# A change to a kernel

A Trainium2 kernel in raw Bass. Each change is traced through the code before it is run; then its result is given, and at the end why.

## The inputs

From the reference program:

~~~python
D_MODEL = 1024
BATCH = 1
SEQ = 256
DEPTH = 1
PLE_DIM = 256
D_POOL = 512
POOL_WINDOWS = (2, 4, 8, 16)
N_POOL_GROUPS = len(POOL_WINDOWS)
POOL_GROUP = D_POOL // N_POOL_GROUPS
D_ATTN = D_MODEL - D_POOL
N_HEADS = 8
HEAD_DIM = D_ATTN // N_HEADS
MOBA_BLOCK = 256
MOBA_TOPK = 3
Q_CHUNK = 32
NUM_BUCKETS = 32
MAX_DISTANCE = 128
D_FF = 2816
CONV_WIDTH = 3
EPS = 1e-6
D_IN = D_POOL + 3 * D_ATTN
DEPTH_2 = 2
N_MEM = 256
N_MIXERS = 3
HEAD_DIM_2 = 64
MIX_HEADS = 12
MIX_WIDTH = MIX_HEADS * HEAD_DIM_2
XA_HEADS = 4
XA_WIDTH = XA_HEADS * HEAD_DIM_2
OUT_IN = MIX_WIDTH + XA_WIDTH
ROPE_THETA = 500000.0
ROT_DIM = HEAD_DIM_2 // 4
LN_EPS = 1e-5
RMS_EPS = 1e-6
DEEPNORM_ALPHA = (2.0 * DEPTH_2) ** 0.25
DEEPNORM_BETA = (8.0 * DEPTH_2) ** -0.25
NSA_KV_HEADS = 4
NSA_GROUP = MIX_HEADS // NSA_KV_HEADS
NSA_KV_WIDTH = NSA_KV_HEADS * HEAD_DIM_2
CMP_LEN = 32
CMP_STRIDE = 16
CMP_HIDDEN = 128
SEL_BLOCK = 64
SEL_TOPK = 16
WINDOW = 512
NSA_QBLOCK = 32
MLA_Q_RANK = 256
def setup_inputs(seed=0):
    out = dict(first_inputs(seed))
    for name, value in second_inputs(seed + 1).items():
        if name != "x":
            out[name + "_2"] = value
    return out
def setup_inputs(seed=0):
    import zlib
    import numpy as np
    out = dict(_drawn_inputs(seed))
    spreads = {}
    factors = {'conv_b': 3.584,
     'nsa_cmp_pe_2': 6.227,
     'mla_q_norm_2': 8.0,
     'mla_kv_norm_2': 8.0,
     'moe_b_grp_2': 6.314,
     'moe_b_exp_2': 8.0}
    for name, (base, spread) in spreads.items():
        noise = np.random.default_rng([zlib.crc32(name.encode()), seed]).standard_normal(out[name].shape)
        drawn = base * np.exp(spread * noise) if base else spread * noise
        out[name] = __import__('jax').numpy.asarray(drawn.astype(out[name].dtype))
    for name, factor in factors.items():
        out[name] = (out[name] * factor).astype(out[name].dtype)
    return out
~~~

## The kernel

This version passes the check below. Parts that the changes do not touch are left out, as marked.

~~~python
from contextlib import ExitStack
import numpy as np
import concourse.bass as bass
from concourse import mybir
F32 = mybir.dt.float32
I32 = mybir.dt.int32
ALU = mybir.AluOpType
ACT = mybir.ActivationFunctionType
AX = mybir.AxisListType
T, D = 256, 1024
KC = 8
BIG = 1.0e30
DFF = 2816
NJ = DFF // 128
ALPHA = 4.0 ** 0.25
CAP = 64
NCMP = 15
TWO_PI_INV = float(np.float32(1.0 / (2.0 * np.pi)))
MAGIC = float(1.5 * 2.0 ** 23)
def two_pi_parts():
    parts, rest = [], 2.0 * np.pi
    for _ in range(4):
        m, e = np.frexp(rest)
        p = np.ldexp(np.floor(m * 512.0) / 512.0, e)
        parts.append(float(p))
        rest -= p
    return parts
def constants():
    ident = np.eye(128, dtype=np.float32)
    p = np.arange(128)[:, None]
    s = np.arange(256)[None, :]
    causal = np.where(s - 128 <= p, 0.0, BIG).astype(np.float32)
    j = np.arange(384)
    dist = 255 - j
    n = np.maximum(dist, 0)
    nf = np.maximum(n, 1).astype(np.float32)
    large = 16 + (np.log(nf / np.float32(16)) / np.float32(np.log(8.0)) * np.float32(16)).astype(np.int32)
    bucket = np.where(n < 16, n, np.minimum(large, 31))
    onehot = np.zeros((33, 384), np.float32)
    ok = dist >= 0
    onehot[bucket[ok], j[ok]] = -1.0
    onehot[32, ~ok] = BIG
    cnt = np.zeros((4, 16), np.float32)
    for g, w in enumerate((2, 4, 8, 16)):
        cnt[g] = np.float32(1.0) / np.minimum(np.arange(16) + 1, w).astype(np.float32)
    inv = np.concatenate([
        np.float32(500000.0) ** (-np.arange(0, 16, 2, dtype=np.float32) / np.float32(16)),
        np.float32(10000.0) ** (-np.arange(0, 32, 2, dtype=np.float32) / np.float32(32)),
    ]).astype(np.float32)
    end = np.arange(NCMP) * 16 + 31
    t = np.arange(256)
    cok = (end[None, :] <= t[:, None]).astype(np.float32).reshape(2, 128, NCMP).transpose(1, 0, 2)
    rank = np.array([4.0, 3.0, 2.0, 1.0], np.float32)
    row = np.concatenate([inv, cnt.reshape(-1), rank])
    row = np.broadcast_to(row, (128, row.size))
    return np.ascontiguousarray(np.concatenate(
        [ident, causal, np.ascontiguousarray(cok).reshape(128, 30), row, ident[::-1],
         (p < np.arange(128)[None, :]).astype(np.float32), np.ones((128, 128), np.float32),
         np.broadcast_to(np.arange(CAP, dtype=np.float32) - 1000.0, (128, CAP))], axis=1), np.float32), onehot
C_ID, C_MASK, C_COK, C_INV, C_CNT, C_RANK, C_FLIP, C_UP, C_ONE, C_IOTA = 0, 128, 384, 414, 438, 502, 506, 634, 762, 890
C_ALL = C_IOTA + CAP
class Queue:
    def __init__(self, sem, serial=False):
        self.sem, self.count, self.ops, self.seen = sem, 0, [], {}
        self.serial = serial
    def wait(self, *toks):
        for tok in toks:
            if tok is None:
                continue
            if isinstance(tok, list):
                self.wait(*tok)
                continue
            sem, n = tok
            if self.seen.get(sem.name, 0) < n:
                self.seen[sem.name] = n
                self.ops.append(("wait", sem, n))
    def do(self, fn, *toks, inc=True):
        self.wait(*toks)
        if self.serial and self.count:
            self.wait((self.sem, self.count))
        if not inc:
            self.ops.append(("op", fn, None, 0))
            return None
        self.count += 1
        self.ops.append(("op", fn, self.sem, 1))
        return (self.sem, self.count)
    def dma(self, fn, sem, *toks):
        self.wait(*toks)
        self.ops.append(("op", fn, sem, 16))
    def emit(self, eng, ops=None):
        for op in self.ops if ops is None else ops:
            if op[0] == "wait":
                eng.wait_ge(op[1], op[2])
            elif op[0] == "branch":
                n = eng.value_load(op[1], min_val=0, max_val=T)
                with eng.If(n <= CAP):
                    self.emit(eng, op[2])
                with eng.Else():
                    self.emit(eng, op[3])
            elif op[0] == "level":
# ... lines 101 to 108 left out
    def __init__(self, ap):
        self.ap, self.free = ap, []
        Place.made.append(self)
class Ring:
    def __init__(self, places):
        self.places, self.at = places, 0
    def take(self):
        p = self.places[self.at % len(self.places)]
        self.at += 1
        return p
def build(nc, ins, out, const, onehot, scratch):
    ctx = ExitStack()
    Place.made.clear()
    with ctx:
        def sb(name, shape, dt=F32):
            return ctx.enter_context(nc.sbuf_tensor(name, shape, dt))
        def sem(name):
            return ctx.enter_context(nc.semaphore(name))
        PE, V, S, G, SP = (Queue(sem(n)) for n in ("s_pe", "s_dve", "s_act", "s_pool", "s_sp"))
        G.serial = V.serial = S.serial = True
        banks = [Place(ctx.enter_context(nc.psum_tensor(f"ps{i}", [128, 512], F32))) for i in range(8)]
        work = Ring(banks[0:4])
        acc = banks[4:8]
        NSLOT = 5
# ... lines 133 to 139 left out
        def fetch(units):
            got = [stream(*u) for u in units]
            ahead.extend(got)
        def fork(count, tok, short, long):
# ... lines 144 to 165 left out
            join = []
            for k, q in enumerate(queues):
                two = [e[0][k] for e in ends]
                q.count = max(c for c, _, _ in two) + 1
                if q is SP:
                    q.count -= 1
                else:
                    for c, _, ops in two:
                        ops.append(("level", q.count - c))
                    join.append((q.sem, q.count))
                q.seen = {n: min(two[0][1][n], two[1][1][n]) for n in two[0][1] if n in two[1][1]}
                q.ops = start[k][2] + [("branch", count, two[0][2], two[1][2])]
            for p in Place.made:
                p.free = list(join)
            return join
        def stream(*parts):
            if ahead:
                return ahead.pop(0)
            sl = wring.take()
            for dst, src in parts:
                SP.dma(lambda e, d=dst(sl.ap), s=src: e.dma_start(d, s), sl.sem, sl.free)
                sl.n += 16
            sl.free = []
            return sl, (sl.sem, sl.n)
        def cols(w, kc, n0, n):
            return (lambda a: a[:, 0:kc * n].rearrange("p (c n) -> p c n", c=kc),
                    w[:, n0:n0 + n].rearrange("(c p) n -> p c n", p=128))
        def wview(sl, kc, n):
            return sl.ap[:, 0:kc * n].rearrange("p (c n) -> p c n", c=kc)
        x = sb("x", [128, 2, D])
        hT = sb("hT", [128, KC, T])
        yT = sb("yT", [128, KC, T])
        z = sb("z", [128, 2, D])
        cst = sb("cst", [128, C_ALL])
        colv = sb("colv", [128, 112])
        gains = [Place(sb(f"gain{i}", [128, D])) for i in range(2)]
        for i, g in enumerate(gains):
            g.sem, g.n = sem(f"s_g{i}"), 0
        arena = sb("arena", [128, 12360])
        Lb = Ring([Place(sb(f"L{i}", [128, 512])) for i in range(2)])
        Pb = Ring([Place(sb(f"P{i}", [128, 512])) for i in range(3)])
        Tb = Ring([Place(sb(f"PT{i}", [128, 512])) for i in range(3)])
        small = sb("small", [128, 1600])
        mkT = sb("mkT", [128, 2, 2, T])
        mv = sb("mv", [128, 2, 2, T])
        wge = sb("wge", [128, 2, KC, 20])
        bge = sb("bge", [128, 2, 20])
        w2c = sb("w2c", [128, 2, 64])
        ident = cst[:, C_ID:C_ID + 128]
        mask = cst[:, C_MASK:C_MASK + 256]
        cok = cst[:, C_COK:C_COK + 30].rearrange("p (t n) -> p t n", t=2)
        sm_at = [0]
        def sm(n):
            a = small[:, sm_at[0]:sm_at[0] + n]
            sm_at[0] += n
            return a
        ar_at = [0]
        def ar(n):
            a = arena[:, ar_at[0]:ar_at[0] + n]
            ar_at[0] += n
            assert ar_at[0] <= 12360
            return a
        G_MIX, G_FFN, PSC, QN, KN, CW, CB = 0, 8, 16, 20, 22, 23, 89
        s_x, s_cst, s_mem, s_small = sem("s_x"), sem("s_cst"), sem("s_mem"), sem("s_small")
        s_early, s_bias, s_out = sem("s_early"), sem("s_bias"), sem("s_out")
        ar_at[0] = 0
        mem = ar(2 * D).rearrange("p (t d) -> p t d", t=2)
        memT = ar(KC * T).rearrange("p (c t) -> p c t", c=KC)
        rows = ar(128)
        relx = ar(8)
# ... lines 236 to 255 left out
        NROWS = at
# ... lines 257 to 284 left out
        def gain(i, row):
            g = gains[i]
            SP.dma(lambda e, a=g.ap, r=row: e.dma_start(a[:, :], r.partition_broadcast(128)), g.sem, g.free)
            g.n += 16
            g.free = []
            return g, (g.sem, g.n)
        half_pow = sm(8)
        k_pow = G.do(lambda e: e.memset(half_pow, -0.5))
        def rsqrt(dst, src, eps, scale, tok):
            a = V.do(lambda e: e.tensor_scalar(dst, src, scale, eps, ALU.mult, ALU.add), tok)
            n = src.shape[-1]
            return G.do(lambda e: e.tensor_tensor(dst, dst, half_pow[:, 0:n], ALU.pow), a, k_pow)
# ... lines 297 to 299 left out
        flip = [0]
        def evac(dst, src, tok, scale=None, eng=None):
            if eng is None:
                flip[0] ^= 1
                eng = "S" if flip[0] else "V"
            if eng == "S":
                if scale is None:
                    return S.do(lambda e: e.copy(dst, src), tok)
                return S.do(lambda e: e.mul(dst, src, scale), tok)
            if scale is None:
                return V.do(lambda e: e.tensor_copy(dst, src), tok)
            return V.do(lambda e: e.tensor_scalar(dst, src, scale, None, ALU.mult), tok)
        def turn(src, dst, tok, gcol=None, dfree=()):
# ... lines 313 to 331 left out
        def rms_turn(src, tok, gcol, dst, dfree=()):
            for t in range(2):
                a = S.do(lambda e, t=t: e.activation(z[:, t, :], src[:, t, :], ACT.Square,
                                                     accum_out=sq[:, t:t + 1]), tok)
            r = rsqrt(rstd[:, 0:2], sq[:, 0:2], 1e-6, 1.0 / D, a)
            for t in range(2):
                k = V.do(lambda e, t=t: e.tensor_scalar(z[:, t, :], src[:, t, :], rstd[:, t:t + 1], None, ALU.mult), r)
            return turn(z, dst, k, gcol, dfree)
        def lin_tok(lT, ltok, kcs, w, n0, n, use):
            sl, wt = stream(cols(w, kcs, n0, n))
            wv = wview(sl, kcs, n)
            for t in range(2):
                bk = work.take()
                PE.wait(ltok, bk.free, wt)
                for k in range(kcs):
                    d = PE.do(lambda e, b=bk.ap, k=k, t=t: e.matmul(
# ... lines 348 to 352 left out
        def lin_feat(lT, ltok, kcs, w, n0, n, use):
            sl, wt = stream(cols(w, kcs, n0, n))
            wv = wview(sl, kcs, n)
            for c in range(n // 256):
                bk = work.take()
                PE.wait(ltok, bk.free, wt)
                for q in range(2):
                    for k in range(kcs):
# ... lines 361 to 366 left out
        def out_proj(lT, ltok, w, use):
            for hf in range(2):
                d = lin_tok(lT, ltok, KC, w, hf * 512, 512, lambda t, b, tok, hf=hf: use(t, hf, b, tok))
            return d
        def rms_add(g, gtok, ytoks, ss):
            a = V.do(lambda e: e.tensor_reduce(sq[:, 4:6], ss, AX.X, ALU.add), ytoks)
            r = rsqrt(rstd[:, 2:4], sq[:, 4:6], 1e-6, 1.0 / D, a)
            res = []
            for t in range(2):
                k = V.do(lambda e, t=t: e.scalar_tensor_tensor(
                    z[:, t, :], z[:, t, :], rstd[:, 2 + t:3 + t], g.ap[:, :], ALU.mult, ALU.mult), r, gtok)
                k2 = G.do(lambda e, t=t: e.tensor_tensor(x[:, t, :], x[:, t, :], z[:, t, :], ALU.add), k)
                res.append(k2)
            g.free = [k]
            return res
        ss4 = sm(4).rearrange("p (t h) -> p t h", t=2)
        def keep_sq(t, hf, b, tok):
            a = V.do(lambda e: e.tensor_copy(z[:, t, hf * 512:hf * 512 + 512], b[:, :]), tok)
            jk = Lb.take()
            k = S.do(lambda e: e.activation(jk.ap[:, :], z[:, t, hf * 512:hf * 512 + 512], ACT.Square,
                                            accum_out=ss4[:, t, hf:hf + 1]), a, jk.free)
            jk.free = [k]
            return k
        st = sm(24).rearrange("p (t h s) -> p t h s", t=2, h=2)
        mvv = sm(4).rearrange("p (t s) -> p t s", t=2)
        def add_stats(t, hf, b, tok):
            a = V.do(lambda e: e.scalar_tensor_tensor(
                z[:, t, hf * 512:hf * 512 + 512], x[:, t, hf * 512:hf * 512 + 512], ALPHA, b[:, :],
                ALU.mult, ALU.add), tok)
            V.do(lambda e: e.bn_stats(st[:, t, hf, :], z[:, t, hf * 512:hf * 512 + 512]), a)
            return a
# ... lines 398 to 490 left out
        def pair_jobs(heads, make):
            jobs = []
            for h in range(heads):
                for t in range(2):
                    j = make(h, t)
                    j.update(t=t, half=h % 2, pair=h // 2, first=(h % 2 == 0 and t == 0), last=(h % 2 == 1 and t == 1))
                    jobs.append(j)
            return jobs
        def msk(t):
            return (mask[:, 128:256], 128) if t == 0 else (mask[:, 0:256], 256)
        bk = work.take()
# ... lines 502 to 504 left out
        bk.free = [T_col]
# ... lines 506 to 529 left out
        T_trig = S.do(lambda e: e.activation(trig, trig, ACT.Sin), b1)
        def rope(x1, x2, k, lo, hi, heads, tmp, tok, p=128):
            n = hi - lo
            c, s = trig[0:p, 0, k, lo:hi], trig[0:p, 1, k, lo:hi]
# ... lines 534 to 544 left out
        bk = work.take()
# ... lines 546 to 548 left out
        bk.free = [k]
# ... lines 550 to 564 left out
        bk = work.take()
        d = PE.do(lambda e, b=bk.ap: e.transpose(b[:, 0:64], pes[0:64, :], ident[0:64, 0:64]), bk.free)
        T_peT = V.do(lambda e, b=bk.ap: e.tensor_copy(peT, b[:, 0:64]), d)
        bk.free = [T_peT]
# ... lines 569 to 575 left out
            def keep_k(c, b, tok, i=i):
                k = evac(mkT[:, i, :, :], b[:, :].rearrange("p (c t) -> p c t", c=2), tok)
                T_mk.append(k)
                return k
            def keep_v(t, b, tok, i=i):
                k = evac(mv[:, i, t, :], b[:, 0:256], tok)
                T_mk.append(k)
                return k
# ... lines 584 to 593 left out
        def keep(dst, key, scale=None):
            def use(c, b, tok):
                k = evac(dst[:, 2 * c:2 * c + 2, :], b[:, :].rearrange("p (c t) -> p c t", c=2), tok, scale)
                toks[key].append(k)
                return k
            return use
        lin_feat(hT, T_hT, KC, w_in, 512, 512, keep(qT, "q", -0.125))
        lin_feat(hT, T_hT, KC, w_in, 1024, 512, keep(kT, "k"))
        def keep_vt(t, b, tok):
            k = evac(vt[:, t, :], b[:, :], tok)
            toks["v"].append(k)
            return k
# ... lines 606 to 608 left out
        def moba(h, t):
            w = 128 * (t + 1)
            r, c = 64 * (h % 2), h // 2
            bt = btab[:, h, 128:256] if t == 0 else btab[:, h, :]
            return dict(S=[(qT[r:r + 64, c, t * 128:t * 128 + 128], kT[r:r + 64, c, 0:w], w, bt, None)],
                        v=[[vt[:, s, h * 64:h * 64 + 64] for s in range(2)]])
        def moba_out(p, b, tok):
            k = evac(yT[:, 4 + p, :], b[:, 0:256], tok)
            T_y.append(k)
            return k
# ... lines 619 to 641 left out
        def keep_y(t, hf, b, tok):
            k = keep_sq(t, hf, b, tok)
            yk.append(k)
            return k
# ... lines 646 to 648 left out
        ar_at[0] = 0
# ... lines 650 to 659 left out
        for u in range(NJ // 2):
# ... lines 661 to 666 left out
            for q in range(2):
                j = 2 * u + q
                bk = work.take()
                PE.wait(bk.free, wt, T_h2)
                for gv in range(2):
                    for k in range(KC):
# ... lines 673 to 690 left out
        bk = work.take()
# ... lines 692 to 696 left out
        bk.free = [T_pT]
        w_down = ins["w_down"][0]
        for u in range(6):
# ... lines 700 to 703 left out
            for c in range(n):
                j = 4 * u + c
                PE.wait(wt, T_f[j])
                if j == 0:
                    PE.wait(*[b.free for b in acc])
# ... lines 709 to 722 left out
        def keep_sg(t, hf, b, tok):
            k = S.do(lambda e: e.activation(sgm[:, t, hf * 512:hf * 512 + 512], b[:, :], ACT.Sigmoid), tok)
            return k
# ... lines 726 to 728 left out
        sl, wt = stream((lambda a: a[:, 0:2048].rearrange("p (c n) -> p c n", c=2),
                         ins["w_ple"][0].rearrange("(c p) n -> p c n", p=128)))
        wv = wview(sl, 2, 1024)
        for o in range(4):
            t, hf = o // 2, o % 2
            bk = work.take()
            PE.wait(bk.free, wt, T_pT)
            for k in range(2):
                d = PE.do(lambda e, b=bk.ap, k=k, t=t, hf=hf, wv=wv: e.matmul(
# ... lines 738 to 745 left out
        sl.free = [d]
        def cross(i, xqT, tok):
            def make(h, t):
                r, c = 64 * (h % 2), h // 2
                return dict(S=[(xqT[r:r + 64, c, t * 128:t * 128 + 128], mkT[r:r + 64, i, c, :], 256, None, None)],
                            v=[[mv[:, i, s, h * 64:h * 64 + 64] for s in range(2)]])
            def fin(p, b, tok2):
                k = evac(yT[:, 6 + p, :], b[:, 0:256], tok2)
                T_y.append(k)
                return k
            attention(pair_jobs(4, make), [*tok, *T_mk], fin)
        def turn_cols(src, c0, chunks, dst, tok, scale=None, step=128):
            res = []
            for c in range(0, chunks, 2):
# ... lines 760 to 784 left out
        def bc(a, n=4):
            return a.unsqueeze(2).broadcast_to([128, 2, n])
        def first_max(dst, src, mx, tok):
            a = V.do(lambda e: e.tensor_reduce(mx, src, AX.X, ALU.max), tok)
            a = V.do(lambda e: e.tensor_tensor(c4, src, bc(mx), ALU.is_equal), a)
            a = V.do(lambda e: e.tensor_tensor(c4, c4, rank, ALU.mult), a)
            a = V.do(lambda e: e.tensor_reduce(r2[4], c4, AX.X, ALU.max), a)
            return V.do(lambda e: e.tensor_tensor(dst, c4, bc(r2[4]), ALU.is_equal), a)
# ... lines 793 to 795 left out
        def moe(i, tok, after):
# ... lines 797 to 837 left out
            for col, rows_, l, t, first, last in ((0, 128, up, 0, True, True), (16, 128, one, 0, True, False),
                                                  (16, 128, up, 1, False, True), (32, 1, one[:, 0:1], 0, True, False),
                                                  (32, 1, one[:, 0:1], 1, False, True)):
                d = PE.do(lambda e, b=bk.ap, c=col, r=rows_, l=l, t=t, f=first, z_=last: e.matmul(
                    b[0:r, c:c + 16], l, pick[:, t, :, :].rearrange("p g j -> p (g j)"), start=f, stop=z_), inc=last)
            a = V.do(lambda e, b=bk.ap: e.tensor_reduce(most, b[0:1, 32:48], AX.X, ALU.max), d)
            T_most = V.do(lambda e: e.tensor_copy(most_i, most), a)
# ... lines 845 to 850 left out
            order.append(("d", 15))
            def unit(kind, ex):
                if kind == "d":
                    return [(lambda a: a[:, 0:4096].rearrange("p (c n) -> p c n", c=4),
                             ins["moe_w_down_2"][i, ex].rearrange("(c p) n -> p c n", p=128))]
                return [cols(ins["moe_w_gate_2" if kind == "g" else "moe_w_up_2"][i, ex], KC, 0, 512)]
            fetch([unit(*u) for u in order[:NSLOT]])
            todo = list(order)
            def weights(kind, ex):
                assert todo.pop(0) == (kind, ex)
                sl, wt = stream(*unit(kind, ex))
                return sl, wt, wview(sl, 4, 1024) if kind == "d" else wview(sl, KC, 512)
            def short():
                todo[:] = order
                ur, yb = Ring(banks[0:2]), banks[2:4]
                P4 = hT[:, :, :].rearrange("p c t -> p (c t)").rearrange("p (t e s) -> p t e s", t=2, e=16)
                Pg4 = z[:, :, :].rearrange("p t (e s) -> p t e s", e=16)
                kP = []
                for t in range(2):
                    io = cst[:, C_IOTA:C_IOTA + CAP].unsqueeze(1).broadcast_to([128, 16, CAP])
                    pt = pos[:, t * 16:t * 16 + 16].unsqueeze(2).broadcast_to([128, 16, CAP])
                    k = V.do(lambda e, t=t, io=io, pt=pt: e.tensor_tensor(P4[:, t], io, pt, ALU.is_equal), T_pos)
                    kP.append(k)
                for t in range(2):
                    gt = gate[:, t, :].unsqueeze(2).broadcast_to([128, 16, CAP])
                    kG = G.do(lambda e, t=t, gt=gt: e.tensor_tensor(Pg4[:, t], P4[:, t], gt, ALU.mult), kP)
                def gather(p):
                    xg = xgs.take()
                    ks = []
                    for hf in range(2):
                        bk = ur.take()
                        PE.wait(bk.free, kP)
                        for c in range(4):
                            for t in range(2):
                                d = PE.do(lambda e, b=bk.ap, c=c, t=t, kc=4 * hf + c: e.matmul(
                                    b[:, c * 128:c * 128 + 128], x[:, t, kc * 128:kc * 128 + 128],
                                    P4[:, t, 2 * p:2 * p + 2, :].rearrange("p e s -> p (e s)"),
                                    start=(t == 0), stop=(t == 1)), inc=(c == 3 and t == 1))
                        k = evac(xg.ap[:, hf * 512:hf * 512 + 512], bk.ap[:, :], [d, *xg.free])
                        bk.free = [k]
                        ks.append(k)
                    bk, bt = ur.take(), bts.take()
                    PE.wait(bk.free, kG)
                    for t in range(2):
                        d = PE.do(lambda e, b=bk.ap, t=t: e.transpose(
                            b[:, t * 128:t * 128 + 128], Pg4[:, t, 2 * p:2 * p + 2, :].rearrange("p e s -> p (e s)"),
                            ident), inc=(t == 1))
                    kb = evac(bt.ap, bk.ap[:, 0:256], [d, *bt.free])
                    bk.free = [kb]
                    return xg, ks, bt, kb
                def down(ex, hd, kh):
                    sl, wt, wv = weights("d", ex)
                    r = 64 * (ex % 2)
                    PE.wait(wt, kh)
                    if ex % 2 == 0:
                        PE.wait(yb[0].free, yb[1].free)
                    for hf in range(2):
                        for f in range(4):
                            d = PE.do(lambda e, hf=hf, f=f, r=r, wv=wv, hd=hd: e.matmul(
                                yb[hf].ap[r:r + 64, :], hd.ap[:, f * CAP:f * CAP + CAP], wv[:, f, hf * 512:hf * 512 + 512],
                                start=(f == 0), stop=(f == 3)), inc=(hf == 1 and f == 3))
                    sl.free, hd.free = [d], [d]
                    if ex % 2 == 0:
                        return None
                    ye = yes.take()
                    ks = []
                    for hf in range(2):
                        k = evac(ye.ap[:, hf * 512:hf * 512 + 512], yb[hf].ap[:, :], [d, *ye.free])
                        yb[hf].free = [k]
                        ks.append(k)
                    return ye, ks
                def scatter(p, ye, ky, bt, kb):
                    PE.wait(ky, kb)
                    if p == 0:
                        PE.wait(*[b.free for b in acc])
                    for o in range(4):
                        t, hf = o // 2, o % 2
                        d = PE.do(lambda e, o=o, t=t, hf=hf: e.matmul(
                            acc[o].ap[:, :], bt.ap[:, t * 128:t * 128 + 128], ye.ap[:, hf * 512:hf * 512 + 512],
                            start=(p == 0), stop=(p == 7)), inc=(o == 3))
                    ye.free, bt.free = [d], [d]
                got = {0: gather(0)}
                prev, back = None, None
                for ex in range(16):
                    p = ex // 2
                    xg, kx, bt, kb = got[p]
                    sg, gt_, wg = weights("g", ex)
                    su, ut_, wu = weights("u", ex)
                    bk, hd, tm = ur.take(), hds1.take(), tms1.take()
                    PE.wait(bk.free, kx)
                    for gv, wv, wt in ((0, wg, gt_), (1, wu, ut_)):
                        PE.wait(wt)
                        for f in range(4):
                            for k in range(KC):
                                c0 = k * 128 + (ex % 2) * CAP
                                d = PE.do(lambda e, b=bk.ap, gv=gv, f=f, k=k, wv=wv, c0=c0, xg=xg: e.matmul(
                                    b[:, (gv * 4 + f) * CAP:(gv * 4 + f) * CAP + CAP], wv[:, k, f * 128:f * 128 + 128],
                                    xg.ap[:, c0:c0 + CAP], start=(k == 0), stop=(k == KC - 1)),
                                    inc=(f == 3 and k == KC - 1))
                        (sg if gv == 0 else su).free = [d]
                    if ex % 2:
                        xg.free = [d]
                    a = S.do(lambda e, b=bk.ap, t=tm.ap: e.activation(t, b[:, 0:4 * CAP], ACT.Silu), d, tm.free)
                    a = V.do(lambda e, b=bk.ap, t=tm.ap, h=hd.ap: e.tensor_tensor(
                        h, t, b[:, 4 * CAP:8 * CAP], ALU.mult), a, hd.free)
                    tm.free, bk.free = [a], [a]
                    if ex % 2 and p + 1 < 8:
                        got[p + 1] = gather(p + 1)
                    if prev is not None:
                        y = down(*prev)
                        if back is not None:
                            scatter(*back)
                            back = None
                        if y is not None:
                            pp = prev[0] // 2
                            back = (pp, *y, *got[pp][2:4])
                    prev = (ex, hd, a)
                y = down(*prev)
                if back is not None:
                    scatter(*back)
                scatter(7, *y, *got[7][2:4])
                fetch(after)
            def long():
                todo[:] = order
                bk = work.take()
                PE.wait(bk.free)
                for t in range(2):
                    d = PE.do(lambda e, b=bk.ap, t=t: e.transpose(
                        b[0:16, t * 128:t * 128 + 128], gate[:, t, :], ident), inc=(t == 1))
                T_gT = V.do(lambda e, b=bk.ap: e.tensor_copy(gT[0:16, :], b[0:16, 0:256]), d)
                bk.free = [T_gT]
                def down(ex, hd, toks_h):
                    sl, wt, wv = weights("d", ex)
                    PE.wait(wt, *toks_h)
                    if ex == 0:
                        PE.wait(*[b.free for b in acc])
                    for f in range(4):
                        for o in range(4):
                            t, hf = o // 2, o % 2
                            d = PE.do(lambda e, o=o, t=t, hf=hf, f=f, wv=wv, hd=hd.ap: e.matmul(
                                acc[o].ap[:, :], hd[:, f * 256 + t * 128:f * 256 + t * 128 + 128],
                                wv[:, f, hf * 512:hf * 512 + 512], start=(ex == 0 and f == 0),
                                stop=(ex == 15 and f == 3)), inc=(f == 3 and o == 3))
                    sl.free = [d]
                    hd.free = [d]
                prev = None
                for ex in range(16):
                    hd = hds.take()
                    sg, gt_, wg = weights("g", ex)
                    su, ut_, wu = weights("u", ex)
                    bk = work.take()
                    d = PE.do(lambda e, b=bk.ap, ex=ex: e.matmul(
                        b[:, 0:256], ident[0:16, ex:ex + 1].broadcast_to([16, 128]), gT[0:16, :],
                        start=True, stop=True), bk.free, T_gT)
                    gbc = gbcs.take()
                    kb = S.do(lambda e, b=bk.ap, g=gbc.ap: e.copy(g, b[:, 0:256]), d, gbc.free)
                    bk.free = [kb]
                    toks_h = []
                    for f in range(4):
                        bk = work.take()
                        PE.wait(bk.free, gt_, ut_)
                        for gv, wv in ((0, wg), (1, wu)):
                            for k in range(KC):
                                d = PE.do(lambda e, b=bk.ap, gv=gv, wv=wv, k=k, f=f: e.matmul(
                                    b[:, gv * 256:gv * 256 + 256], wv[:, k, f * 128:f * 128 + 128], hT[:, k, :],
                                    start=(k == 0), stop=(k == KC - 1)), inc=(gv == 1 and k == KC - 1))
                        tm = tms.take()
                        a = S.do(lambda e, b=bk.ap, t=tm.ap: e.activation(t, b[:, 0:256], ACT.Silu), d, tm.free)
                        a = V.do(lambda e, b=bk.ap, t=tm.ap: e.tensor_tensor(t, t, b[:, 256:512], ALU.mult), a)
                        bk.free = [a]
                        k = G.do(lambda e, t=tm.ap, g=gbc.ap, h=hd.ap, f=f: e.tensor_tensor(
                            h[:, f * 256:f * 256 + 256], t, g, ALU.mult), a, kb, hd.free)
                        tm.free = [k]
                        toks_h.append(k)
                    gbc.free = [k]
                    sg.free = su.free = [d]
                    if prev is not None:
                        down(*prev)
                    prev = (ex, hd, toks_h)
                down(*prev)
                fetch(after)
# ... lines 1032 to 1041 left out
        ar_at[0] = 0
        NP = 2600
# ... lines 1044 to 1058 left out
            def keep_pj(t, b, tok, c=c, n=n):
                k = evac(pj[:, t, c * 512:c * 512 + n], b[:, 0:n], [tok, *T_ar])
                pv.append(k)
                return k
# ... lines 1063 to 1087 left out
        for kv in range(2):
# ... lines 1089 to 1092 left out
            b2 = [work.take(), work.take()]
            PE.wait(wt, T_kc, b2[0].free, b2[1].free)
            for l in range(32):
                for hf in range(2):
# ... lines 1097 to 1119 left out
        bk = work.take()
# ... lines 1121 to 1125 left out
        bk.free = [T_kcT]
        pc = [ar(180).rearrange("p (h n) -> p h n", h=12) for _ in range(2)]
# ... lines 1128 to 1160 left out
        for c in range(6):
            bk = work.take()
            PE.wait(bk.free, T_pc)
            for q in range(4):
                h, t = 2 * c + q // 2, q % 2
                d = PE.do(lambda e, b=bk.ap, q=q, h=h, t=t: e.transpose(
                    b[0:NCMP, q * 128:q * 128 + 128], pc[t][:, h, :], ident), inc=(q == 3))
            T_PcT = evac(PcT2[c][0:NCMP, :, :],
                         bk.ap[0:NCMP, :].rearrange("p (h t) -> p h t", h=2), d)
            bk.free = [T_PcT]
            pv.append(T_PcT)
        def nsa(h, t):
            mk, w = msk(t)
            r, c, kv = 64 * (h % 2), h // 2, h // 3
            q = qT2[r:r + 64, c, t * 128:t * 128 + 128]
            return dict(
                S=[(q, ksT[r:r + 64, kv + 1 - h % 2, 0:w], w, mk, sgt[:, t, 3 * h + 1:3 * h + 2]),
                   (q, kwT[r:r + 64, kv + 1 - h % 2, 0:w], w, mk, sgt[:, t, 3 * h + 2:3 * h + 3])],
                v=[[pj[:, s, 1536 + kv * 64:1536 + kv * 64 + 64] for s in range(2)],
                   [pj[:, s, 2048 + kv * 64:2048 + kv * 64 + 64] for s in range(2)]],
                extra=[(kcm[1][0:NCMP, kv, :], PcT[h][0:NCMP, t * 128:t * 128 + 128])])
        def mix_out(p, b, tok):
            k = evac(yT[:, p, :], b[:, 0:256], tok)
            T_y.append(k)
            return k
        V.wait(T_gate)
        attention(pair_jobs(12, nsa), [*T_q, *T_ks, *T_kw, *pv, *T_cm, *T_kc], mix_out)
        cross(0, xqT, T_xq)
        def join(i):
            def use(t, hf, b, tok):
                return add_stats(t, hf, b, tok)
            out_proj(yT, list(T_y), ins["w_out_2"][i], use)
            return layer_norm(i, 0)
        T_xa = join(0)
        T_mixed = list(T_xa)
        ar_at[0] = 0
        hds = Ring([Place(ar(1024)) for _ in range(2)])
        gbcs = Ring([Place(ar(256)) for _ in range(2)])
        tms = Ring([Place(ar(256)) for _ in range(3)])
        gT = ar(256)
        ar_at[0] = 0
        xgs = Ring([Place(ar(1024)) for _ in range(2)])
        bts = Ring([Place(ar(256)) for _ in range(3)])
        yes = Ring([Place(ar(1024)) for _ in range(2)])
        hds1 = Ring([Place(ar(256)) for _ in range(2)])
        tms1 = Ring([Place(ar(256)) for _ in range(2)])
        w_m = ins["mla_w_in_2"][0]
        u_uq = (lambda a: a[:, 0:2304].rearrange("p (c n) -> p c n", c=2),
                ins["mla_w_uq_2"][0].rearrange("(c p) n -> p c n", p=128))
        u_ukv = (lambda a: a[:, 0:1536], ins["mla_w_ukv_2"][0])
        T_xb = moe(0, T_xa, [[cols(w_m, KC, 0, 512)], [cols(w_m, KC, 512, 160)], [u_uq], [u_ukv],
                             [cols(ins["w_out_2"][1], KC, 0, 512)]])
        T_y.clear()
        T_xT = turn(x, hT, T_xb)
        ar_at[0] = 0
        pm = ar(2 * 672).rearrange("p (t n) -> p t n", t=2)
        cqT = ar(2 * T).rearrange("p (c t) -> p c t", c=2)
        ckT = ar(T).rearrange("p (c t) -> p c t", c=1)
        xqT2 = ar(2 * T).rearrange("p (c t) -> p c t", c=2)
        qks = [Place(ar(768).rearrange("p (t h d) -> p t h d", t=2, h=4)) for _ in range(2)]
        trq = [ar(64).rearrange("p (h d) -> p h d", h=4) for _ in range(4)]
        vm = ar(2 * 768).rearrange("p (t h d) -> p t h d", t=2, h=12)
        qT3 = ar(12 * T).rearrange("p (h t) -> p h t", h=12)
        kT3 = ar(12 * T).rearrange("p (h t) -> p h t", h=12)
        assert ar_at[0] <= 12360
        pv2 = []
        for n0, n in ((0, 512), (512, 160)):
            def keep_pm(t, b, tok, n0=n0, n=n):
                k = evac(pm[:, t, n0:n0 + n], b[:, 0:n], [tok, *T_xb])
                pv2.append(k)
                return k
            lin_tok(hT, T_xT, KC, w_m, n0, n, keep_pm)
        sqm = sm(4).rearrange("p (n t) -> p n t", n=2)
        rsm = sm(4).rearrange("p (n t) -> p n t", n=2)
        jk = Lb.take()
        S.wait(jk.free)
        for t in range(2):
            for n, (c0, w) in enumerate(((0, 256), (256, 128))):
                a = S.do(lambda e, t=t, n=n, c0=c0, w=w: e.activation(
                    jk.ap[:, 0:w], pm[:, t, c0:c0 + w], ACT.Square, accum_out=sqm[:, n, t:t + 1]), pv2)
        jk.free = [a]
        r0 = rsqrt(rsm[:, 0, :], sqm[:, 0, :], 1e-6, 1.0 / 256, a)
# ... lines 1243 to 1252 left out
        bk = work.take()
# ... lines 1254 to 1260 left out
        bk.free = [k]
        T_cq.append(k)
        bk = work.take()
# ... lines 1264 to 1269 left out
        bk.free = [k]
# ... lines 1271 to 1321 left out
        def mla(h, t):
            mk, w = msk(t)
            return dict(S=[(qT3[0:96, h, t * 128:t * 128 + 128], kT3[0:96, h, 0:w], w, mk, None)],
                        v=[[vm[:, s, h, :] for s in range(2)]])
# ... lines 1326 to 1334 left out
        def _(e):
            SP.emit(e)
        @block.tensor
        def _(e):
            PE.emit(e)
        @block.vector
        def _(e):
            V.emit(e)
        @block.scalar
        def _(e):
            S.emit(e)
        @block.gpsimd
        def _(e):
            G.emit(e)
_INS = ["x", "p", "rel_bias", "g_mix_pre", "g_mix_post", "g_ffn_pre", "g_ffn_post", "w_in", "w_pool", "pool_scale",
# ... lines 1350 to 1353 left out
def kernel(**inputs):
# ... lines 1355 to 1360 left out
    def give(name, a):
        arrays[name] = a
        return nc.dram_tensor(name, a.shape, _mybir.dt.from_np(a.dtype), kind="ExternalInput").ap()
    for name in _INS:
        args[name] = give(f"in_{name}", _np.ascontiguousarray(inputs[name]))
    cst, onehot = constants()
    cst_d, oh_d = give("const_rows", cst), give("const_onehot", onehot)
    scratch = nc.dram_tensor("bias_rows", (8, 384), F32, kind="Internal").ap()
    out = nc.dram_tensor("out", (1, T, D), F32, kind="ExternalOutput").ap()
# ... lines 1370 to 1373 left out
~~~

## The check

Each version is built for the chip and then run in the instruction-level simulator with its race detector on. The run must end, and the outputs must be finite and agree with the reference within bounds. A version can fail by a data race, a semaphore race, a deadlock, NaN or inf, wrong values, a read of memory that it has not written, or a refusal by the build. The simulator fills memory that was never written with NaN and refuses most reads of bytes that still belong to an earlier tile.

## Change 1, to the kernel above

~~~diff
--- before.py
+++ after.py
@@ -3,6 +3,7 @@
 import concourse.bass as bass
 from concourse import mybir
 F32 = mybir.dt.float32
+F32R = mybir.dt.float32r
 I32 = mybir.dt.int32
 ALU = mybir.AluOpType
 ACT = mybir.ActivationFunctionType
@@ -56,9 +57,11 @@
     return np.ascontiguousarray(np.concatenate(
         [ident, causal, np.ascontiguousarray(cok).reshape(128, 30), row, ident[::-1],
          (p < np.arange(128)[None, :]).astype(np.float32), np.ones((128, 128), np.float32),
-         np.broadcast_to(np.arange(CAP, dtype=np.float32) - 1000.0, (128, CAP))], axis=1), np.float32), onehot
+         np.broadcast_to(np.arange(CAP, dtype=np.float32) - 1000.0, (128, CAP)),
+         np.concatenate([np.eye(CAP)] * 2)], axis=1), np.float32), onehot
 C_ID, C_MASK, C_COK, C_INV, C_CNT, C_RANK, C_FLIP, C_UP, C_ONE, C_IOTA = 0, 128, 384, 414, 438, 502, 506, 634, 762, 890
-C_ALL = C_IOTA + CAP
+C_TWO = C_IOTA + CAP
+C_ALL = C_TWO + CAP
 class Queue:
     def __init__(self, sem, serial=False):
         self.sem, self.count, self.ops, self.seen = sem, 0, [], {}
@@ -201,6 +204,10 @@
         gains = [Place(sb(f"gain{i}", [128, D])) for i in range(2)]
         for i, g in enumerate(gains):
             g.sem, g.n = sem(f"s_g{i}"), 0
+        with ExitStack() as same:
+            xgr = [same.enter_context(nc.sbuf_tensor(f"xgr{i}", [128, 2048], F32R)) for i in range(2)]
+            whr = [same.enter_context(nc.sbuf_tensor(f"whr{i}", [128, 2, 512], F32R)) for i in range(3)]
+            wlr = [same.enter_context(nc.sbuf_tensor(f"wlr{i}", [128, 2, 512], F32R)) for i in range(3)]
         arena = sb("arena", [128, 12360])
         Lb = Ring([Place(sb(f"L{i}", [128, 512])) for i in range(2)])
         Pb = Ring([Place(sb(f"P{i}", [128, 512])) for i in range(3)])
@@ -876,6 +883,7 @@
                     kG = G.do(lambda e, t=t, gt=gt: e.tensor_tensor(Pg4[:, t], P4[:, t], gt, ALU.mult), kP)
                 def gather(p):
                     xg = xgs.take()
+                    v = xg.ap.rearrange("p (e k h s) -> p h k e s", e=2, k=KC, h=2)
                     ks = []
                     for hf in range(2):
                         bk = ur.take()
@@ -886,7 +894,12 @@
                                     b[:, c * 128:c * 128 + 128], x[:, t, kc * 128:kc * 128 + 128],
                                     P4[:, t, 2 * p:2 * p + 2, :].rearrange("p e s -> p (e s)"),
                                     start=(t == 0), stop=(t == 1)), inc=(c == 3 and t == 1))
-                        k = evac(xg.ap[:, hf * 512:hf * 512 + 512], bk.ap[:, :], [d, *xg.free])
+                        b4 = bk.ap[:, :].rearrange("p (c e s) -> p c e s", c=4, e=2)
+                        for ee in range(2):
+                            hi, lo = (v[:, h, 4 * hf:4 * hf + 4, ee, :] for h in range(2))
+                            k = S.do(lambda e, hi=hi, b4=b4, ee=ee: e.copy(hi, b4[:, :, ee, :]), d, xg.free)
+                            k = V.do(lambda e, hi=hi, lo=lo, b4=b4, ee=ee: e.tensor_tensor(
+                                lo, b4[:, :, ee, :], hi.bitcast(F32), ALU.subtract), k)
                         bk.free = [k]
                         ks.append(k)
                     bk, bt = ur.take(), bts.take()
@@ -898,8 +911,29 @@
                     kb = evac(bt.ap, bk.ap[:, 0:256], [d, *bt.free])
                     bk.free = [kb]
                     return xg, ks, bt, kb
+                parts, dn, cut = [], {}, [0]
+                def split():
+                    ex, r = divmod(cut[0], 8)
+                    if ex == 16:
+                        return
+                    kind, j = "gu"[r // 4], r % 4
+                    cut[0] += 1
+                    if r == 0 and ex >= 2:
+                        dn[ex - 2] = weights("d", ex - 2)
+                    if j == 0:
+                        now[:] = weights(kind, ex)
+                    sl, wt, wv = now
+                    pc = pieces.take()
+                    hi, lo = pc.ap
+                    src = wv[:, 2 * j:2 * j + 2, :]
+                    a = S.do(lambda e: e.copy(hi[:, :, :], src), wt, pc.free)
+                    k = V.do(lambda e: e.tensor_tensor(lo[:, :, :], src, hi[:, :, :].bitcast(F32), ALU.subtract), a, wt)
+                    if j == 3:
+                        sl.free = [k]
+                    parts.append((pc, k))
+                now = []
                 def down(ex, hd, kh):
-                    sl, wt, wv = weights("d", ex)
+                    sl, wt, wv = dn.pop(ex) if ex in dn else weights("d", ex)
                     r = 64 * (ex % 2)
                     PE.wait(wt, kh)
                     if ex % 2 == 0:
@@ -929,45 +963,58 @@
                             acc[o].ap[:, :], bt.ap[:, t * 128:t * 128 + 128], ye.ap[:, hf * 512:hf * 512 + 512],
                             start=(p == 0), stop=(p == 7)), inc=(o == 3))
                     ye.free, bt.free = [d], [d]
+                prev = None
+                for _ in range(3):
+                    split()
                 got = {0: gather(0)}
-                prev, back = None, None
                 for ex in range(16):
                     p = ex // 2
                     xg, kx, bt, kb = got[p]
-                    sg, gt_, wg = weights("g", ex)
-                    su, ut_, wu = weights("u", ex)
-                    bk, hd, tm = ur.take(), hds1.take(), tms1.take()
-                    PE.wait(bk.free, kx)
-                    for gv, wv, wt in ((0, wg, gt_), (1, wu, ut_)):
-                        PE.wait(wt)
-                        for f in range(4):
-                            for k in range(KC):
-                                c0 = k * 128 + (ex % 2) * CAP
-                                d = PE.do(lambda e, b=bk.ap, gv=gv, f=f, k=k, wv=wv, c0=c0, xg=xg: e.matmul(
-                                    b[:, (gv * 4 + f) * CAP:(gv * 4 + f) * CAP + CAP], wv[:, k, f * 128:f * 128 + 128],
-                                    xg.ap[:, c0:c0 + CAP], start=(k == 0), stop=(k == KC - 1)),
-                                    inc=(f == 3 and k == KC - 1))
-                        (sg if gv == 0 else su).free = [d]
+                    raw = []
+                    for gv in range(2):
+                        bk = ur.take()
+                        PE.wait(bk.free, kx)
+                        for j in range(4):
+                            pc, kp = parts.pop(0)
+                            PE.wait(kp)
+                            for q in range(2):
+                                c0 = (ex % 2) * 1024 + (2 * j + q) * 128
+                                for w in pc.ap:
+                                    d = PE.do(lambda e, b=bk.ap, xg=xg.ap, c0=c0, w=w, q=q, f=(j == 0 and q == 0
+                                              and w is pc.ap[0]), z_=(j == 3 and q == 1 and w is pc.ap[1]): e.matmul(
+                                        b[:, :], xg[:, c0:c0 + 128], w[:, q, :], start=f, stop=z_),
+                                        inc=(q == 1 and w is pc.ap[1]))
+                            pc.free = [d]
+                            if gv == 0 or j == 0:
+                                split()
+                        r = (Lb, Pb)[gv].take()
+                        k = evac(r.ap[:, :], bk.ap[:, :], [d, *r.free], eng="SV"[gv])
+                        bk.free = [k]
+                        raw.append((r, k))
                     if ex % 2:
                         xg.free = [d]
+                    for _ in range(3):
+                        split()
+                    y = down(*prev) if prev is not None else None
+                    bk, hd, tm = ur.take(), hds1.take(), tms1.take()
+                    PE.wait(bk.free)
+                    for gv, (r, k) in enumerate(raw):
+                        PE.wait(k)
+                        for f in range(4):
+                            d = PE.do(lambda e, b=bk.ap, o=(gv * 4 + f) * CAP, r=r.ap, f=f: e.matmul(
+                                b[:, o:o + CAP], r[:, f * 128:f * 128 + 128], cst[:, C_TWO:C_TWO + CAP],
+                                start=True, stop=True), inc=(f == 3))
+                        r.free = [d]
                     a = S.do(lambda e, b=bk.ap, t=tm.ap: e.activation(t, b[:, 0:4 * CAP], ACT.Silu), d, tm.free)
                     a = V.do(lambda e, b=bk.ap, t=tm.ap, h=hd.ap: e.tensor_tensor(
                         h, t, b[:, 4 * CAP:8 * CAP], ALU.mult), a, hd.free)
                     tm.free, bk.free = [a], [a]
                     if ex % 2 and p + 1 < 8:
                         got[p + 1] = gather(p + 1)
-                    if prev is not None:
-                        y = down(*prev)
-                        if back is not None:
-                            scatter(*back)
-                            back = None
-                        if y is not None:
-                            pp = prev[0] // 2
-                            back = (pp, *y, *got[pp][2:4])
+                    if y is not None:
+                        scatter(p - 1, *y, *got[p - 1][2:4])
                     prev = (ex, hd, a)
                 y = down(*prev)
-                if back is not None:
-                    scatter(*back)
                 scatter(7, *y, *got[7][2:4])
                 fetch(after)
             def long():
@@ -1198,10 +1245,11 @@
         gbcs = Ring([Place(ar(256)) for _ in range(2)])
         tms = Ring([Place(ar(256)) for _ in range(3)])
         gT = ar(256)
-        ar_at[0] = 0
-        xgs = Ring([Place(ar(1024)) for _ in range(2)])
+        ar_at[0] = 10240
+        xgs = Ring([Place(a[:, :]) for a in xgr])
+        pieces = Ring([Place(a) for a in zip(whr, wlr)])
         bts = Ring([Place(ar(256)) for _ in range(3)])
-        yes = Ring([Place(ar(1024)) for _ in range(2)])
+        yes = Ring([Place(yT[:, 4 * i:4 * i + 4, :].rearrange("p c t -> p (c t)")) for i in range(2)])
         hds1 = Ring([Place(ar(256)) for _ in range(2)])
         tms1 = Ring([Place(ar(256)) for _ in range(2)])
         w_m = ins["mla_w_in_2"][0]
~~~

### Trace

1. The hunks in order.
- `F32R` is named.
- `constants` gains a [128,64] block of two stacked eye(64). `C_TWO` = 954, `C_ALL` = 1018.
- `xgr` (2×[128,2048]), `whr` and `wlr` (3×[128,2,512] each) are allocated and released before `arena`.
- `gather` writes hi/lo halves into `xg` with S and V.
- `split` turns weight slots into hi/lo pieces. `down` takes preloaded slots from `dn`.
- The expert loop multiplies with x stationary into a full `ur` bank, evacuates to `Lb`/`Pb`, and turns back with `C_TWO`.
- `bts`, `hds1`, `tms1` move to arena offset 10240, and `yes` moves to `yT`.

2. Space and aliasing. Released tensors: 2×8192 + 6×4096 = 40960 bytes per partition = 10240 floats, which is the new `ar_at` start. Then 768 + 512 + 512 ends at 12032 ≤ 12360. Visible total in bytes, taking slots at 16384 (a "d" unit needs 4096 floats): slots 81920, x/hT/yT/z 32768, cst 4072, colv 448, gains 8192, arena 49440, L/P/T 16384, small 6400, mkT and mv 8192, wge/bge/w2c 1952; sum 209768. About 208 KiB (212992) is usable by the Trainium skill's SBUF page. The change's lasting growth is 256 bytes. Omitted allocations prevent a complete sum, but the printed one fits.

3. Does the wider arena use hit live data? Formerly `short` used 0..5888; now it uses 0..12032. MLA's layout, reset to 0, already covers 1344+512+256+512+1536+256+1536+3072+3072 = 12096 floats, so nothing can live there across MLA. At moe(0) the NSA buffers feed attention, then `join`, layer norm, the router and `T_most`. Each engine needs the count for its branch. The waiting lines of `fork` are left out, so the exact wait is unseen. S's first `split` copies wait only for `wt` and `pc.free`, hence they rest on that branch entry.

4. Weight order. `weights` asserts its order, whose building lines are partly out; the old calls gave g0 u0 g1 u1 d0 g2 u2 d1 ... g15 u15 d14 d15. New: `if r == 0 and ex >= 2` calls d(ex-2) just before g(ex), giving g0 u0 g1 u1 d0 g2 u2 d1 ..., and d14, d15 come from `down`. Splits: 3 at first, then 4+1+3 = 8 per expert. Before ex 15 there are 123; five more reach 128 during its g pass and u j=0, so `down(14)` asks for d14 after u15. At ex=1, 19 splits exist before `down(0)`, and d0 is taken at the 17th. The assertion holds.

5. Slot reuse with five slots: is `sl.free` assigned before the next load takes the slot? Load 5 (g2) takes g0's slot, freed by split 4 (`if j == 3`). Load 7 (d1) takes g1's, freed by split 12. Load 9 (u3) takes d0's and is asked at split 29, while `down(0)` ran after 19. Generally u(k+3) comes at cut 8k+28 and `down(k)` after 8k+19. At the end `after` takes the slots of d13, g15, u15, d14, d15, all freed. The V token `k` at j=3 covers every earlier V subtraction since V is serial, and each followed its S copy.

6. Pieces ring of three. Pieces 0, 1, 2 are made first; after consuming 0, piece 3 takes slot 0 with `pc.free = [d]`. In u: after j=0 consumes 8ex+4, piece 8ex+7 takes its place; j=1..3 consume 5, 6, 7, and the three later splits refill them. `parts.pop(0)` at u j=3 needs index 8ex+7 with 8ex+8 made. The `inc` falls on the lo matmul of q=1, the last reader. No early overwrite.

7. Deadlock. Every token names an operation traced earlier, and each queue runs in traced order, SP included: u3's load waits `down(0)`, which waits d0, loaded in the first five. No cycle arises.

8. Arithmetic. `"p (e k h s) -> p h k e s"` places hi at e·1024+k·128 and lo 64 further. Stationary `xg[:, c0:c0 + 128]` with c0=(ex%2)·1024+k·128 therefore holds 64 hi and 64 lo columns. Output rows 0–63 and 64–127 sum hi and lo products over both weight parts: start only at j=0,q=0,hi, stop at j=3,q=1,lo. One output is 512 fp32 columns, one bank. The turn `r.T @ two` adds row s and 64+s and yields features on partitions and slots on columns, as `hd` had. Both operands are F32R in the first product and both F32 in the turn. The Trainium skill does not give F32R's mantissa; hi plus lo keeps the residue if the copy rounds.

9. PSUM rings. `ur` takes: gather A,B,A; raw B,A; turn B; next raw A,B. Each take waits `bk.free`, set by evac or by the SiLU product before the next take. `yb` and `acc` keep their use, and `scatter(p - 1, ...)` at even ex uses the y of expert ex-1. At the end `scatter(7, ...)` closes the sums.

10. `gather` on one bank: S copies ee=0, V subtracts ee=0 after it, but S's ee=1 copy waits only `d`, `xg.free` and its own predecessor. So can S and V read the same bank together? Yes: nothing orders S's ee=1 read with V's ee=0 read. The Trainium skill's PSUM page says ScalarE and VectorE reads of one bank × quadrant collide even at disjoint columns. No byte is written, so there is no ordinary data race; it counts only if the check treats read against read as a bank conflict. This remains open.

11. Old buffers in new roles. `yT` as `ye`: its readers were `out_proj` matmuls before `T_xa`; the evac waits `d` from `down`, later on PE, whose matmuls complete in order. The next `yT` writes follow `T_xb`. `bts` (3) and `xgs` (2): gather(p+1) reuses the bt of p-2, freed at ex 2p-2, and the xg of p-1, freed at ex 2p-1. `Lb`/`Pb` wait `r.free`. `cst` gains its columns from the same array; its load line is out.

12. Operand legality: V reads one PSUM and one SBUF input in `gather`, and two SBUF inputs starting at partition 0 in `split`. S writes SBUF. GpSimd touches nothing new.

13. Weighing: order, slot reuse, rings and arithmetic all close on printed lines. The riskiest new data access is S's early write into `whr` over the old arena, which the fork's branch entry should order. The concurrent S/V bank reads of step 10 would fail first as a bank conflict if read pairs are checked. The likelier forecast is a pass.

Verdict before the run: it passes the check (chance of passing: 64 in 100).

### Result

The version failed with a data race.

~~~text
PsumBankConflict: PSUM bank conflict (core 0): DVE READ(ps0) and the earlier Activation READ(ps0) both use PSUM bank 0, partitions 0-31, and nothing orders them: the earlier instruction is Activation instruction #249 and engine DVE is only synchronized with Activation instructions through #248.
Prior Instruction I-12502 : ACT TensorCopy wait:S[s_act]>=211 out=[dt.float32r@xgr0_set+1024:[[2048, 128], [128, 4], [1, 64]]] in=[dt.float32@ps0_set+64:[[512, 128], [128, 4], [1, 64]]]  update:S[s_act]++1
Current Instruction I-9442 : DVE TensorTensor wait:S[s_dve]>=548 out=[dt.float32r@xgr0_set+64:[[2048, 128], [128, 4], [1, 64]]] in=[dt.float32@ps0_set:[[512, 128], [128, 4], [1, 64]], dt.float32@xgr0_set:[[2048, 128], [128, 4], [1, 64]]] op=AluOpType.subtract  update:S[s_dve]++1
~~~

## Trying a fix

Step 10 holds: Activation #249, the ee=1 copy from `ps0_set+64`, and DVE's ee=0 subtraction share bank 0, while DVE is synchronized only through #248, the ee=0 copy. The ee=1 copy must wait for that subtraction. Other printed PSUM readers are already chained or use different banks.

~~~diff
--- before.py
+++ after.py
@@ -896,7 +896,8 @@
                                     start=(t == 0), stop=(t == 1)), inc=(c == 3 and t == 1))
                         b4 = bk.ap[:, :].rearrange("p (c e s) -> p c e s", c=4, e=2)
+                        k = d
                         for ee in range(2):
                             hi, lo = (v[:, h, 4 * hf:4 * hf + 4, ee, :] for h in range(2))
-                            k = S.do(lambda e, hi=hi, b4=b4, ee=ee: e.copy(hi, b4[:, :, ee, :]), d, xg.free)
+                            k = S.do(lambda e, hi=hi, b4=b4, ee=ee: e.copy(hi, b4[:, :, ee, :]), k, xg.free)
                             k = V.do(lambda e, hi=hi, lo=lo, b4=b4, ee=ee: e.tensor_tensor(
                                 lo, b4[:, :, ee, :], hi.bitcast(F32), ALU.subtract), k)
~~~

The order becomes PE, S ee=0, V ee=0, S ee=1, V ee=1, with `bk.free` still the last V token, so no two engines read the bank together. Each new wait names an operation traced earlier, so no cycle arises, and no space is added. The remaining risk is what the first conflict hid: the F32R products' accuracy, or another ordering fault later in `short`. The printed waits there close, so a pass is likelier. Chance of passing: 77 in 100.

The patched version passed the check.

The run confirms that the added order removes the bank conflict and that no further failure shows; the patched version was not run on a chip. The patch cures the fault. It gives up only the overlap of the ee=1 copy with the ee=0 subtraction, which the bank forbids. Making that subtraction wait for the ee=1 copy would order the pair as well.

## Why change 1 failed

By the message and the Trainium skill's PSUM page, two different engines may not use one bank × 32-partition quadrant at once, reads included. Before the change one `evac` call read the whole bank with one engine, and `bk.free` then guarded the next write. By the same page a chip would be harmed where the streams overlap: `PSUM_COLLISION`, status 1004, mostly wrong data read (not run).

The trace in hindsight. Step 10 found the pair and cited the page that calls read pairs a collision. It then left open whether the check "treats read against read as a bank conflict", and step 13 forecast a pass. The doubt had little basis: the PSUM page says that reads against reads are included and reports ScalarE-read with VectorE-read raising the error on 20/20 executes. The list of failures under "The check" does not name bank conflicts, so it is the run that shows the check counting a pair of reads.

Step 3 misstates one thing: the first S copy also carries the serial wait on S's own count, beside `wt` and `pc.free`; this does not bear on the fault. The trace named no second fault, and the run of the patched version showed none. Step 9's ring count stands, though the first two banks of `gather` are freed by the V subtraction and not by `evac`; it followed only reuse of a bank by the next taker, not two readers inside one take.

To carry over. When one evacuation of a PSUM bank is split between ScalarE and VectorE, check that each engine's accesses to that bank are ordered against all of the other's in the same 32-partition quadrant, reads and disjoint columns included; a token from the first of several copies does not cover the later ones.
